# A change to a kernel

A Trainium2 kernel in Tile. Each change is traced through the code before it is run; then its result is given, and at the end why.

## The inputs

From the reference program:

~~~python
D_MODEL = 1024
BATCH = 1
SEQ = 512
DEPTH = 2
GRID_W = 64
N_META = 16
HEAD_DIM = 64
ATTN_HEADS = 8
ATTN_KV_HEADS = 2
ATTN_GROUP = ATTN_HEADS // ATTN_KV_HEADS
ATTN_WIDTH = ATTN_HEADS * HEAD_DIM
ATTN_KV_WIDTH = ATTN_KV_HEADS * HEAD_DIM
NA_HEADS = 8
NA_WIDTH = NA_HEADS * HEAD_DIM
NA_KH_MAX = 8
NA_KW = 16
Q_BLOCK = 128
ROPE_THETA = 10000.0
EPS = 1e-6
IN_SPLITS = (ATTN_WIDTH, ATTN_KV_WIDTH, ATTN_KV_WIDTH, ATTN_WIDTH,
             NA_WIDTH, NA_WIDTH, NA_WIDTH, NA_WIDTH, D_MODEL, D_MODEL)
IN_COLS = ATTN_WIDTH * 2 + ATTN_KV_WIDTH * 2 + NA_WIDTH * 4 + D_MODEL * 2
kernel_name = "hybrid_gqa_natten_gated_encoder"
_drawn_inputs = setup_inputs
def setup_inputs(seed: int = 0) -> dict:
    key = jax.random.key(seed)
    ks = jax.random.split(key, 12)
    f32 = jnp.float32
    x = jax.random.normal(ks[0], (BATCH, SEQ, D_MODEL), f32)
    meta_tokens = jax.random.normal(ks[1], (N_META, D_MODEL), f32)
    norm_g = 1.0 + 0.05 * jax.random.normal(ks[2], (DEPTH, D_MODEL), f32)
    w_in = jax.random.normal(ks[3], (DEPTH, D_MODEL, IN_COLS), f32) * D_MODEL ** -0.5
    q_norm_g = 1.0 + 0.05 * jax.random.normal(ks[4], (DEPTH, HEAD_DIM), f32)
    k_norm_g = 1.0 + 0.05 * jax.random.normal(ks[5], (DEPTH, HEAD_DIM), f32)
    na_rpb = 0.1 * jax.random.normal(ks[6], (DEPTH, NA_HEADS, 2 * NA_KH_MAX - 1, 2 * NA_KW - 1), f32)
    w_o_attn = jax.random.normal(ks[7], (DEPTH, ATTN_WIDTH, D_MODEL), f32) * ATTN_WIDTH ** -0.5
    w_o_na = jax.random.normal(ks[8], (DEPTH, NA_WIDTH, D_MODEL), f32) * NA_WIDTH ** -0.5
    w_out = jax.random.normal(ks[9], (DEPTH, D_MODEL, D_MODEL), f32) * D_MODEL ** -0.5
    final_norm_g = 1.0 + 0.05 * jax.random.normal(ks[10], (D_MODEL,), f32)
    return {"x": x, "meta_tokens": meta_tokens, "norm_g": norm_g, "w_in": w_in,
            "q_norm_g": q_norm_g, "k_norm_g": k_norm_g, "na_rpb": na_rpb,
            "w_o_attn": w_o_attn, "w_o_na": w_o_na, "w_out": w_out,
            "final_norm_g": final_norm_g}
def setup_inputs(seed=0):
    import zlib
    import numpy as np
    out = dict(_drawn_inputs(seed))
    spreads = {}
    factors = {'norm_g': 7.448, 'q_norm_g': 8.0, 'k_norm_g': 8.0, 'na_rpb': 8.0}
    for name, (base, spread) in spreads.items():
        noise = np.random.default_rng([zlib.crc32(name.encode()), seed]).standard_normal(out[name].shape)
        drawn = base * np.exp(spread * noise) if base else spread * noise
        out[name] = __import__('jax').numpy.asarray(drawn.astype(out[name].dtype))
    for name, factor in factors.items():
        out[name] = (out[name] * factor).astype(out[name].dtype)
    return out
~~~

## The kernel

This version passes the check below. Parts that the changes do not touch are left out, as marked.

~~~python
from collections import deque
from contextlib import ExitStack
import numpy as np
import concourse.bass as bass
import concourse.tile as tile
from concourse import mybir
from concourse.masks import make_identity
from concourse._compat import with_exitstack
F32 = mybir.dt.float32
F32R = mybir.dt.float32r
I32 = mybir.dt.int32
AF = mybir.ActivationFunctionType
ALU = mybir.AluOpType
AX = mybir.AxisListType
P = 128
D = 1024
KT = 8
GW, GH = 64, 8
NREAL = GW * GH
NMETA = 16
NTOK = NREAL + NMETA
HALF = NTOK // 2
NKEY = NTOK + 2 * NMETA
LAST = NTOK - P
HD = 64
EPS = 1e-6
NEG = -1e30
DEPTH = 2
GQA_AT = ({"scores": (0, 2), "transposes": (3, 4), "meta": 5, "sums": (5, 7)},
# ... lines 30 to 37 stand in the diff
NCHUNK = 58
LAG = 3
BLK = ((0, 0, 208), (208, 64, 272), (480, 208, 272), (752, 352, 208))
BLK_META = (176, 112, 112, 176)
def _window_index():
    key = list(range(192)) + [-1] * 16 + list(range(192, 320)) + [-1] * 16 + list(range(320, 512)) + [-1] * 16
    idx = np.empty((P, 960), np.int64)
    for b, (base, k0, n) in enumerate(BLK):
        for i in range(n):
            kt = key[k0 + i]
            for p in range(P):
                q = P * b + p
                c, r = q // GH, q % GH
                if kt < 0:
                    v = 466
                else:
                    kc, kr = kt // GH, kt % GH
# ... lines 55 to 58 left out
def _rope_tables():
    p = np.arange(NREAL)
    row = np.concatenate([(p % GH), np.zeros(NMETA)]).astype(np.float32)
    col = np.concatenate([(p // GH), np.zeros(NMETA)]).astype(np.float32)
# ... lines 63 to 65 left out
    cos, sin = np.cos(ang).T, np.sin(ang).T
# ... lines 67 to 70 left out
def trunk_kernel(ctx: ExitStack, tc: tile.TileContext, xT, w, gn, gf, bias, rope, out):
# ... lines 72 to 74 left out
    slots = ctx.enter_context(tc.tile_pool(name="slots", bufs=1))
    tiny = ctx.enter_context(tc.tile_pool(name="tiny", bufs=2))
# ... lines 77 to 79 left out
    ps_t = ctx.enter_context(tc.tile_pool(name="ps_t", bufs=2, space=PS))
    ps_a = ctx.enter_context(tc.tile_pool(name="ps_a", bufs=1, space=PS))
    BUFS = {"h": 16, "M": 16, "O": 8, "K": 4, "T": 2, "R": 2, "B": 9, "E": 6, "G": 8, "KB": 4, "KR": 2, "raw": 3, "whi": 4, "wlo": 4}
    def slot(tag, name, dt=F32):
        return slots.tile([P, NKEY if tag in ("KB", "KR") else NTOK], dt, tag=tag, bufs=BUFS[tag], name=name)
    def bank(pool, name, tag):
        return pool.tile([P, 512], F32, tag=tag, name=name)
    def transposed(ps, src, n=P):
# ... lines 88 to 92 left out
        for _ in range(10):
# ... lines 94 to 112 left out
    g_in = [gains[:, KT * l:KT * (l + 1)] for l in range(DEPTH)]
    g_q = [gains[:, 24 + l:25 + l] for l in range(DEPTH)]
    g_k = [gains[:, 26 + l:27 + l] for l in range(DEPTH)]
    padded = {}
    for kind, (cols, n, dt) in {"ga": (256, 1, F32R), "na": (512, 1, F32R), "mm": (NMETA, 1, F32R), "pm": (32, 1, F32)}.items():
        padded[kind] = deque(cpool.tile([P, cols], dt, name=f"{kind}{i}") for i in range(n))
        for t in padded[kind]:
            nc.gpsimd.memset(t.bitcast(F32) if dt is F32R else t, 0.0)
    def pad_tile(kind):
        padded[kind].rotate(1)
        return padded[kind][0]
    x1d = dpool.tile([NREAL, D], F32, name="x1d")
    def rows(hh):
        return slice(HD * hh, HD * hh + HD), slice(HD - HD * hh, P - HD * hh)
    split_at = {}
    def split(hi, lo, src):
        with tc.high_priority():
            split_at["hi"] = nc.scalar.copy(hi, src)
            split_at["any"] = nc.vector.tensor_sub(lo, src, hi.bitcast(F32))
    def newton(out, x, tmp):
        nc.vector.scalar_tensor_tensor(tmp, out, -0.5, out, op0=ALU.mult, op1=ALU.mult)
        nc.vector.tensor_mul(tmp, tmp, x)
        return nc.vector.scalar_tensor_tensor(out, tmp, 1.5, out, op0=ALU.add, op1=ALU.mult)
    def rsqrt(out, x):
        with tc.high_priority():
            e = minus_half.unsqueeze(2) if len(x.shape) == 3 else minus_half
            nc.gpsimd.tensor_tensor(out, x, e.to_broadcast(list(x.shape)), op=ALU.pow)
    order = []
    for l in range(DEPTH):
        cols = [QA, QA + 1, QA + 2, QA + 3, KA, VA]
        for j in range(4):
            cols += [KB + j, QB + j, VB + j, ZB + j, ZA + j]
        order += [(l, c, i) for c in cols for i in range(2)]
        if l == 0:
            order = order[1:2] + order[3:]
        for gate, wo in ((GB, WOB), (GA, WOA)):
# ... lines 149 to 156 stand in the diff
        with ExitStack() as held:
            if "load" in split_at:
                held.enter_context(tc.issue_after(split_at["load"].ins))
# ... lines 160 to 189 stand in the diff
            self.phases, self.now, self.todo, self.due, self.every = phases, 0, deque(), {}, None
        def tick(self):
            self.now += 1
            if self.every:
                self.every()
            for part in self.due.pop(self.now, ()):
                part()
            if self.todo and self.now % 4 == self.phases[l] and self.todo[0][0]():
                for after, part in self.todo.popleft()[1]():
                    if after == 0:
                        part()
                    else:
                        self.due.setdefault(self.now + after, []).append(part)
        def later(self, after, part):
            self.due.setdefault(self.now + after, []).append(part)
# ... lines 205 to 207 left out
    side_na, side_gqa = Side(NA_AT_TICK), Side(GQA_AT_TICK)
    def tick():
        side_na.tick()
        side_gqa.tick()
    def product(l, c, rhs, full, halves=(0, 1), name="pp", spans=None):
        ws = [weights(l, c, i) for i in halves]
        n = 4 * len(ws)
        for a, b in spans or (((0, HALF), (HALF, NTOK)) if full else ((0, NREAL),)):
            ps = bank(ps_p, f"{name}{l}_{c}_{a}", "pp")[:, :b - a]
            for i in range(n):
                wh, wl = (t[:, P * (i % 4):P * (i % 4 + 1)] for t in ws[i // 4])
                rh, rl = rhs[i]
                nc.tensor.matmul(ps, wh, rh[:, a:b], start=i == 0, stop=False)
                nc.tensor.matmul(ps, wh, rl[:, a:b], start=False, stop=False)
                nc.tensor.matmul(ps, wl, rh[:, a:b], start=False, stop=i == n - 1)
                if not full and i == 3 and n == 8:
                    tick()
            with tc.high_priority():
                yield ps, a, b
            tick()
    h_last = {}
    def normed(l, k, x, n):
        hi, lo = slot("h", f"hh{l}_{k}", F32R), slot("h", f"hl{l}_{k}", F32R)
        h_last["hi"] = nc.scalar.mul(hi[:, :n], x, g_in[l][:, k:k + 1])
# ... lines 232 to 240 stand in the diff
        return ss
    def token_tiles(n):
        return [P * t for t in range(4)] + ([LAST] if n > NREAL else [])
    def split_squares(ss, n, name, tag="G"):
        sh, sl = slot(tag, f"ssh{name}", F32R), slot(tag, f"ssl{name}", F32R)
        split(sh[:, :n], sl[:, :n], ss[:, :n])
        return sh, sl
    def inverse_rms(ss, n, name):
        tt = token_tiles(n)
        k = len(tt)
        sh, sl = ss
        ps = bank(ps_t, f"ms{name}", "tp")
        for t, a in enumerate(tt):
            for i, v in enumerate((sh, sl)):
                nc.tensor.matmul(ps[:, 2 * t:2 * t + 2], v[:, a:a + P], mean_d, start=i == 0, stop=i == 1)
        mx = tiny.tile([P, 5], F32, tag="mx", name=f"mx{name}")
        rx = tiny.tile([P, 5], F32, tag="rx", name=f"rx{name}")
        nc.vector.tensor_scalar_add(mx[:, :k], ps[:, :2 * k].rearrange("p (t i) -> p t i", i=2)[:, :, 0], EPS)
        rsqrt(rx[:, :k], mx[:, :k])
        return mx, rx
    pieces, xs, h, done = {}, [], [], [None, None]
    def in_order(part):
        with ExitStack() as held:
            for ins in done:
                if ins is not None:
                    held.enter_context(tc.issue_after(ins))
            part()
    def piece(c, i):
        raw = slot("K", f"rawp{c}_{i}")[:, :2 * P]
        hi, lo = (slot("O", f"w{'hl'[v]}p{c}_{i}", F32R)[:, :2 * P] for v in range(2))
        nc.sync.dma_start(raw, w[0, c][:, 2 * P * i:2 * P * (i + 1)])
        done[0] = nc.scalar.copy(hi, raw).ins
        done[1] = nc.gpsimd.tensor_sub(lo, raw, hi.bitcast(F32)).ins
        pieces[c, i] = hi, lo
    def half(c):
        weights(0, c, 1, 1)
        done[:] = split_at["weights"]
    def feature(k):
        xs.append(slot("M", f"x0_{k}"))
        nc.sync.dma_start(xs[k], xT[k])
        h.append(normed(0, k, xs[k], NTOK))
        done[0] = h_last["hi"].ins
    for part in ((piece, QA, 0), (feature, 0), (piece, QA + 1, 0), (feature, 1), (piece, QA, 1), (piece, QA + 1, 1),
# ... lines 284 to 298 stand in the diff
        first[c] = [(ps[i] if c == QA else ps[:, i, :HALF], a, b) for i, (a, b) in enumerate(ends)]
    for c, k in sorted(((c, k) for c in first for k in range(KT)), key=lambda x: (x[1] + 2 * (x[0] > QA and x[1] > 3), x[0])):
        wh, wl = (t[:, P * (k % 4):P * (k % 4 + 1)] for t in weights(0, c, k // 4, 1)) if k > 3 else (
            t[:, P * (k % 2):P * (k % 2 + 1)] for t in pieces[c, k // 2])
        for wt, rt in ((wh, 0), (wh, 1), (wl, 0)):
            for ps, a, b in first[c]:
                nc.tensor.matmul(ps, wt, h[k][rt][:, a:b], start=k == 0 and wt is wh and rt == 0,
                                 stop=k == KT - 1 and wt is wl)
    for l in range(DEPTH):
        last = l == DEPTH - 1
        full = not last
        N = NTOK if full else NREAL
        def project(c, full=full, l=l):
            return first[c] if l == 0 and c in first else product(l, c, h, full)
        cos, sin = slot("B", f"cos{l}"), slot("B", f"sin{l}")
        nc.sync.dma_start(cos, rope[0])
        nc.sync.dma_start(sin, rope[1])
        mps = ps_s.tile([P, 2, 512], F32, tag="S", name=f"mh{l}")
        def sum_squares(j, n, qh, ql):
            for i, (a, b) in enumerate(((0, HALF), (HALF, n))):
                for v in (qh, ql):
                    nc.tensor.matmul(mps[:10, i, :b - a], sel_h[j], v[:, a:b], start=j == 0 and v is qh,
# ... lines 321 to 340 stand in the diff
            hi = slot(tag, name, F32R)
            nc.scalar.copy(hi[:, :n], x[:, :n])
            lo = x.bitcast(F32R)
            eng.tensor_sub(lo[:, :n], x[:, :n], hi[:, :n].bitcast(F32))
            return hi, lo
        def move(dst, d, src, s, n):
            nc.sync.dma_start(dst[d, :n].bitcast(F32), src[s, :n].bitcast(F32))
        def stack_q(tag, name, q, n, eng):
            hi, lo = halves_of(tag, name + "b", q, n, eng)
            first = slot(tag, name + "a", F32R)
            move(first, up, hi, up, n)
            move(first, down, lo, up, n)
            move(hi, up, lo, down, n)
            return first, hi
        def stack_k(tag, name, k, n, eng):
            both = []
            for i, t in enumerate(halves_of(tag, name + "h0", k, n, eng)):
                pair = [slot(tag, f"{name}{'hl'[i]}{hh}", F32R) if hh or i else t for hh in range(2)]
                for hh in (1, 0):
                    for to in (up, down):
                        if pair[hh] is not t or to is down:
                            move(pair[hh], to, t, (up, down)[hh], n)
                both.append(pair)
            return list(zip(*both))
        def stack_soon(tag, name, k, n):
            pairs = []
            for hh, r in enumerate((up, down)):
                kh, kl = slot(tag, f"{name}h{hh}", F32R), slot(tag, f"{name}l{hh}", F32R)
                for to in (up, down):
                    if hh and to is up:
                        continue
                    nc.scalar.copy(kh[to, :n], k[r, :n])
                    nc.vector.tensor_sub(kl[to, :n], k[r, :n], kh[to, :n].bitcast(F32))
                    if hh:
                        move(kh, up, kh, down, n)
                        move(kl, up, kl, down, n)
                pairs.append((kh, kl))
            return pairs
        def score(ps, q, k, qs, ks):
            nc.tensor.matmul(ps, q[:, qs], k[0][:, ks], start=True, stop=False)
            nc.tensor.matmul(ps, q[:, qs], k[1][:, ks], start=False, stop=True)
        rbc = slot("R", f"rbc{l}")
        st = {}
        def norm_split():
            st["ss"] = split_squares(total["ss"], NTOK, f"{l}")
        def norm_root():
            st["mx"], st["rx"] = inverse_rms(st["ss"], NTOK, f"{l}")
        def norm_spread():
            ps = bank(ps_t, f"rb{l}", "tp")
            for t in range(4):
                nc.tensor.transpose(ps[:, P * t:P * (t + 1)], st["rx"][:, t:t + 1].to_broadcast([P, P]), ident)
            nc.scalar.copy(rbc[:, :NREAL], ps)
            ps = bank(ps_t, f"rbm{l}", "tp")
# ... lines 394 to 417 stand in the diff
            nc.vector.tensor_copy(f, st["r3"][:, t, c].rearrange("p t (n h) -> p (t n) h", h=2).unsqueeze(3)
                                  .to_broadcast([P, n, 2, HD]))
            return f.rearrange("p n h d -> p n (h d)")
        def head_means():
            st["msb"] = slot("G", f"msb{l}")
            nc.scalar.copy(st["msb"][:10].rearrange("p (i t) -> p i t", i=2), mps[:10, :, :HALF])
        def head_roots():
            ps = bank(ps_a, f"mt{l}", "avn")
            for t, a in enumerate(token_tiles(NTOK)):
                nc.tensor.transpose(ps[:, 10 * t:10 * t + 10], st["msb"][:10, a:a + P], ident[:10, :10])
            mh = tiny.tile([P, 50], F32, tag="mh", bufs=1, name=f"mh{l}")
            rh = tiny.tile([P, 50], F32, tag="rh", bufs=1, name=f"rh{l}")
            m3, st["r3"] = (t.rearrange("p (t c) -> p t c", t=5) for t in (mh, rh))
            p3 = ps[:, :50].rearrange("p (t c) -> p t c", t=5)
            e3 = st["mx"].unsqueeze(2).to_broadcast([P, 5, 10])
            nc.vector.scalar_tensor_tensor(m3, e3, EPS, p3, op0=ALU.mult, op1=ALU.add)
            rsqrt(st["r3"][:, :, 8:10], m3[:, :, 8:10])
            r, x = (t[:, :, 0:8] for t in (st["r3"], m3))
            tm = tiny.tile([P, 5, 8], F32, tag="tmh", bufs=1, name=f"tmh{l}")
            nc.vector.tensor_scalar(r.bitcast(I32), x.bitcast(I32), -0.5, float(0x5f3759df), op0=ALU.mult, op1=ALU.add)
            with tc.issue_after(newton(r, x, tm).ins):
                st["fk"] = pair_factors(slice(0, 4), slice(8, 10), 4, "k")
                st["fm"] = pair_factors(slice(4, 5), slice(8, 10), 1, "km")
            for _ in range(2):
                newton(r, x, tm)
            st["r8"] = tiny.tile([P, 4, 8], F32, tag="r8", name=f"r8_{l}")
            nc.vector.tensor_scalar_mul(st["r8"], r[:, 0:4], 0.125)
        def keys_scaled():
            ps = bank(ps_t, f"rk{l}", "tp")
            for t in range(4):
                nc.tensor.transpose(ps[:, P * t:P * (t + 1)], st["fk"][:, t], ident)
            nc.vector.tensor_mul(k[:, :NREAL], k[:, :NREAL], ps)
            ps = bank(ps_t, f"rkm{l}", "tp")
            nc.tensor.transpose(ps[:, :P], st["fm"][:, 0], ident)
            nc.vector.tensor_mul(k[:, NREAL:], k[:, NREAL:], ps[:, P - NMETA:P])
            KA2.extend(stack_soon("K", f"KA{l}", k, NTOK))
        def meta_queries():
            ps = bank(ps_t, f"rqm{l}", "tp")
            qm = tiny.tile([P, 4, NMETA], F32, tag="qm", bufs=1, name=f"qm{l}")
# ... lines 457 to 459 left out
            nc.vector.tensor_mul(qm, qmeta, ps.rearrange("p (j t) -> p j t", j=4)[:, :, P - NMETA:])
            t = tiny.tile([P, 2, 2, 32], F32R, tag="Q2m", bufs=1, name=f"Q2m{l}")
            for hh in range(2):
                r, o = rows(hh)
                src = qm[r].rearrange("p (v j) t -> p v (j t)", v=2)
                nc.vector.tensor_copy(t[r, :, hh], src)
                nc.vector.tensor_sub(t[o, :, hh], src, t[r, :, hh].bitcast(F32))
            Q2m.extend(t[:, v].rearrange("p h t -> p (h t)") for v in range(2))
        KA2, Q2m, started = [], [], []
        for after, part in zip(NORM_AT[l]["heads"], (head_means, head_roots, keys_scaled, meta_queries,
                                                  lambda: started.append(1))):
            if full or part is not meta_queries:
                side_gqa.later(after, part)
# ... lines 473 to 479 stand in the diff
            ps = bank(ps_t, f"vt{name}", "tp")
            for i, (u, a, _) in enumerate(tiles):
                nc.tensor.transpose(ps[:n, P * i:P * (i + 1)], v[:, a:a + n], ident)
            u, e = tiles[0][0], len(tiles)
            src = ps[:n, :P * e].rearrange("p (t h d) -> p t h d", t=e, h=2)
            split(out[:n, u:u + e, :, 0], out[:n, u:u + e, :, 1], src)
            if n == 32:
                for p in (slice(0, 16), slice(64, P)):
                    nc.gpsimd.memset(out[p, u].rearrange("p h s d -> p (h s d)").bitcast(F32), 0.0)
# ... lines 489 to 494 stand in the diff
        def silu_gate(tag, c, name):
            t, th = slot(tag, name), slot(tag, name + "t")
            for ps, a, b in project(c):
                nc.vector.scalar_tensor_tensor(t[:, a:b], ps, 0.5, rbc[:, a:b], op0=ALU.mult, op1=ALU.mult)
                nc.scalar.activation(th[:, a:b], t[:, a:b], AF.Tanh)
            nc.vector.scalar_tensor_tensor(t[:, :N], th[:, :N], 1.0, t[:, :N], op0=ALU.add, op1=ALU.mult)
            return t
        def combine(tag, o, hh, av, c0, n):
            r, q = rows(hh)
            t = slot(tag, f"cmb{nc.next_id()}")
            nc.scalar.copy(t[r, :n], av[q, :n])
            nc.vector.tensor_add(o[r, c0:c0 + n], av[r, :n], t[r, :n])
        def gated(tag, o, gate, name):
            hi, lo = slot(tag, name + "h", F32R), slot(tag, name + "l", F32R)
            nc.vector.tensor_mul(o[:, :N], o[:, :N], gate[:, :N])
            split(hi[:, :N], lo[:, :N], o[:, :N])
            return hi, lo
        def rows2(v):
            return v.rearrange("p s d -> p (s d)")
        def split_down(t, tp, rows, a, b):
            with tc.high_priority():
                nc.scalar.copy(t[:rows, a:b], tp)
                nc.vector.tensor_sub(t[rows:2 * rows, a:b], tp, t[:rows, a:b].bitcast(F32))
        zgate, oa, o_t = {}, [None] * 4, {}
        def softmax(q, qs, kv, n, scale, name):
            S = ps_s.tile([P, 2, 512], F32, tag="S", name=f"S{name}")
            for i in range(2):
                score(S[:n, i, :HALF], q, KA2[kv], qs, slice(HALF * i, HALF * (i + 1)))
            st = tiny.tile([P, 4], F32, tag="st", bufs=6, name=f"st{name}")
            p = slot("M", f"P{name}")
            with tc.high_priority():
                nc.vector.tensor_reduce(st[:n, 0:1], S[:n, :, :HALF], axis=AX.XY, op=ALU.max, negate=True)
                nc.vector.tensor_scalar_mul(st[:n, 1:2], st[:n, 0:1], scale)
                nc.scalar.activation(p[:n].rearrange("p (i k) -> p i k", i=2), S[:n, :, :HALF], AF.Exp,
                                     bias=st[:n, 1:2], scale=scale, accum_out=st[:n, 2:3])
# ... lines 530 to 532 left out
        def global_unit(kv, parts, n, name, done):
# ... lines 534 to 536 left out
            def scores(i):
                q, qs, scale = parts[i]
                c["p"].append(softmax(q, qs, kv, n, scale, f"{name}_{i}"))
            def transposes(kt):
                tp = bank(ps_t, f"pt{name}_{kt}", "tp")
                for i in range(per):
                    for t, p in enumerate(c["p"]):
                        o = width * i + n * t
                        transposed(tp[:, o:o + n], p[:n, P * (kt + i):P * (kt + i + 1)], n)
                th, tl = slot("G", f"pth{name}_{kt}", F32R), slot("G", f"ptl{name}_{kt}", F32R)
                split(th[:, :width * per], tl[:, :width * per], tp[:, :width * per])
                for i in range(per):
                    for v in (th, tl):
                        c["t"].append((VA2[:, kt + i, kv], v[:, width * i:width * (i + 1)]))
            def meta_transposes():
                tp = bank(ps_t, f"ptm{name}", "tp")
                for t, p in enumerate(c["p"]):
                    transposed(tp[:32, n * t:n * t + n], p[:n, NTOK - 32:NTOK], n)
                tm = pad_tile("ga")
                split_down(tm, tp[:32, :width], 32, 0, width)
                c["t"].append((VA2[:, 4, kv], tm[:, :width]))
            def sums(first, last):
                if first == 0:
                    c["av"] = bank(ps_a, f"av{name}", "avg")[:, :width]
                for i in range(first, last):
                    nc.tensor.matmul(c["av"], rows2(c["t"][i][0]), c["t"][i][1], start=i == 0, stop=i == 8)
                if last == 9:
                    done(c["av"])
            steps = [(at, lambda i=i: scores(i)) for i, at in zip(range(len(parts)), GQA_AT[l]["scores"])]
            n_t = 4 // per
            for i, (at, then) in enumerate(zip(GQA_AT[l]["transposes"][:n_t], GQA_AT[l]["sums"][-n_t:])):
                steps.append((at, lambda kt=per * i: transposes(kt)))
                f = 2 * per * (i + 1)
                steps.append((then, lambda a=2 * per * i, b=f + (f == 8): sums(a, b)))
# ... lines 571 to 580 stand in the diff
                o_t[j] = slot("T", f"oa{l}_{j}")
            combine("G", o_t[j], hh, av, 256 * i, 256)
            if hh == 1 and i == 1:
                oa[j] = gated("O", o_t[j], zgate[j], f"oa{l}_{j}")
        def start_meta(kv):
            for j in (2 * kv, 2 * kv + 1):
                if j not in o_t:
                    o_t[j] = slot("T", f"oa{l}_{j}")
            return global_unit(kv, [(Q2m[kv], slice(0, 64), 0.125)], 64, f"m{l}_{kv}", lambda av: meta_done(kv, av))
        def start_unit(hd, i):
            parts = [(Q2[hd], slice(P * t, P * (t + 1)), st["r8"][:, t, hd:hd + 1]) for t in (2 * i, 2 * i + 1)]
            return global_unit(hd // 4, parts, P, f"{l}_{hd}_{i}", lambda av: unit_done(hd, i, av))
        for hd in range(8):
            if full and hd % 4 == 1:
                side_gqa.todo.append((lambda started=started: started, lambda kv=hd // 4: start_meta(kv)))
            for i in range(2):
                ok = (lambda started=started: started) if (hd % 2, i) != (1, 1) else (lambda j=hd // 2: j in zgate)
                side_gqa.todo.append((ok, lambda hd=hd, i=i: start_unit(hd, i)))
        ob, kvq, zb = [None] * 4, {}, {}
        def windowed_head(hd):
            j, hh, nm = hd // 2, hd % 2, f"{l}_{hd}"
            c = {}
            def prepare():
                c["bias"] = slots.tile([P, 960], F32, tag="bias", bufs=2, name=f"bias{nm}")
                nc.sync.dma_start(c["bias"], bias[l, hd])
                c["k"], c["q"] = kvq[j]["k2"][hh], kvq[j]["q2"][hh]
            def scores():
                S = ps_s.tile([P, 2, 512], F32, tag="S", name=f"Sb{nm}")
                st = tiny.tile([P, 3, 4], F32, tag="stb", bufs=3, name=f"stb{nm}")
# ... lines 610 to 613 left out
                for b, (base, k0, n) in enumerate(BLK):
                    i, c0 = b // 2, base - 480 * (b // 2)
                    score(S[:, i, c0:c0 + n], c["q"], c["k"], slice(P * b, P * (b + 1)), slice(k0, k0 + n))
                for b, (base, k0, n) in enumerate(BLK):
                    i, c0 = b // 2, base - 480 * (b // 2)
                    with tc.high_priority():
                        nc.vector.tensor_tensor_reduce(pb[b], S[:, i, c0:c0 + n], c["bias"][:, base:base + n], -1.0, 3e38,
                                                       ALU.add, ALU.min, st[:, 0, b:b + 1])
# ... lines 622 to 669 left out
            def sums():
                VB2, o = kvq[j]["v2"], kvq[j]["o"]
                av = bank(ps_a, f"avb{nm}", "avn")
# ... lines 673 to 681 left out
                if full:
                    av = bank(ps_t, f"avbm{nm}", "tp")
# ... lines 684 to 738 left out
        def merge_half(m, t, c, br, out, spans=None):
            for ps, a, b in product(l, c + m // 2, br, full, (m % 2,), f"y{m % 2}", spans):
# ... lines 741 to 743 left out
        for m in range(8 + LAG):
            if m < 8:
                gates[m] = merge_gate(GB, m)
            if m == LAG - 1:
                side_na.finish()
            if m >= LAG:
                mb.append(slot("B", f"mb{l}_{m - LAG}"))
                for _ in merge_half(m - LAG, gates[m - LAG], WOB, ob, mb[m - LAG]):
                    pass
        mixed = []
        for m in range(8 + LAG):
            if m < 8:
                gates[m] = merge_gate(GA, m)
            if m == LAG - 1:
                side_gqa.finish()
            if m >= LAG:
                ma = slot("G", f"ma{l}_{m - LAG}")
                hi, lo = slot("M", f"mxh{l}_{m}", F32R), slot("M", f"mxl{l}_{m}", F32R)
                end = m == 7 + LAG
                for a, b in merge_half(m - LAG, gates[m - LAG], WOA, oa, ma):
                    if (end and full) or b == N:
                        a = a if end else 0
# ... lines 766 to 773 stand in the diff
        for m in range(8):
            while len(xr) < min(8, m + 3):
                xr.append(slot("G", f"xr{l}_{len(xr)}"))
                nc.sync.dma_start(xr[-1], xT[len(xr) - 1])
            x = xr[m]
            for ps, a, b in product(l, WOUT + m, mixed, full):
                nc.vector.scalar_tensor_tensor(x[:, a:b], ps, 0.5, x[:, a:b], op0=ALU.mult, op1=ALU.add)
            xt = slot("O", f"xt{m}")[:, :NREAL]
            nc.vector.transpose(xt, x[:, :NREAL])
            for i in range(4):
                side_gqa.later(28 + 2 * m + i, lambda m=m, a=32 * i, xt=xt: nc.sync.dma_start(
                    x1d.rearrange("(b i) f -> i b f", i=32)[:, :, P * m + a:P * m + a + 32],
# ... lines 786 to 793 stand in the diff
        for t in range(4):
            xs[f, t] = slot("G", f"xf{f}_{t}")[:, :D // 2]
            in_turn(xs[f, t], x1d[P * t:P * (t + 1), cols])
        gb.append(slot("E", f"gb{f}")[:, :D // 2])
# ... lines 798 to 804 stand in the diff
        for t in range(4):
# ... lines 806 to 812 stand in the diff
                nc.tensor.matmul(ps, ml, wh, start=False, stop=kt == KT - 1)
            end = f == 1 and t == 3
            with tc.high_priority():
                for i, (a, b) in enumerate(((0, D // 4), (D // 4, D // 2)) if end else ((0, D // 2),)):
                    nc.vector.scalar_tensor_tensor(x[:, a:b], ps[:, a:b], 0.5, x[:, a:b], op0=ALU.mult, op1=ALU.add)
                    sq = slot("B", f"sqf{f}_{t}_{i}")
                    nc.scalar.activation(sq[:, a:b], x[:, a:b], AF.Square, accum_out=acc[:, t, f + i:f + i + 1])
                    nc.vector.tensor_scalar(ms[:, t:t + 1], acc[:, t, f + i:f + i + 1], 1.0 / D, ms[:, t:t + 1] if f else EPS,
# ... lines 821 to 823 left out
            else:
                rsqrt(rx[:, t:t + 1], ms[:, t:t + 1])
                with tc.high_priority():
                    nc.scalar.mul(xs[0, t], xs[0, t], rx[:, t:t + 1])
                    nc.scalar.dma_start(out[P * t:P * (t + 1), :D // 2], xs[0, t])
                    nc.vector.scalar_tensor_tensor(x, x, rx[:, t:t + 1], gb[1], op0=ALU.mult, op1=ALU.mult)
                    nc.sync.dma_start(out[P * t:P * (t + 1), D // 2:], x)
    side_gqa.finish()
def kernel(x, meta_tokens, norm_g, w_in, q_norm_g, k_norm_g, na_rpb, w_o_attn, w_o_na, w_out, final_norm_g):
# ... lines 833 to 836 left out
    x, meta_tokens, norm_g, w_in, q_norm_g, k_norm_g, na_rpb, w_o_attn, w_o_na, w_out, final_norm_g = (
        np.asarray(a) for a in (x, meta_tokens, norm_g, w_in, q_norm_g, k_norm_g, na_rpb, w_o_attn, w_o_na,
                                w_out, final_norm_g))
    xr = x[0].reshape(GH, GW, D).transpose(2, 1, 0).reshape(D, NREAL)
    xT = np.concatenate([xr, meta_tokens.T], axis=1).reshape(KT, P, NTOK)
    wi = w_in.reshape(DEPTH, KT, P, 42, P).transpose(0, 3, 2, 1, 4)
    wa = w_o_attn.reshape(DEPTH, 4, P, 4, 2, P).transpose(0, 3, 2, 4, 1, 5).reshape(DEPTH, 4, P, KT, P)
# ... lines 844 to 849 stand in the diff
        + [np.concatenate([k_norm_g[l]] * 2)[:, None] for l in range(DEPTH)], axis=1)
    tab = np.concatenate([na_rpb.reshape(DEPTH, 8, 15 * 31),
                          np.broadcast_to(np.array([NEG, 0.0], np.float32), (DEPTH, 8, 2))], axis=2)
    bias = tab[:, :, _window_index()]
    rope = np.stack(_rope_tables())
    gf = np.broadcast_to(final_norm_g, (P, D))
    ins = {"xT": xT, "w": w, "gains": gains, "gf": gf, "bias": bias, "rope": rope}
    nc = _bacc.Bacc("TRN2", target_bir_lowering=False, num_devices=1)
    arrays, aps = {}, {}
    for name, a in ins.items():
        a = np.ascontiguousarray(a)
        arrays[f"in_{name}_dram"] = a
        aps[name] = nc.dram_tensor(f"in_{name}_dram", a.shape, _mybir.dt.from_np(a.dtype), kind="ExternalInput").ap()
    out = nc.dram_tensor("out_0_dram", (NREAL, D), _mybir.dt.float32, kind="ExternalOutput").ap()
    with _tile.TileContext(nc) as tc:
        trunk_kernel(tc, aps["xT"], aps["w"], aps["gains"], aps["gf"], aps["bias"], aps["rope"], out)
    r = _run(nc, [arrays], core_ids=[0])
    got = r.results[0]["out_0_dram"].reshape(GW, GH, D).transpose(1, 0, 2).reshape(1, NREAL, D)
    return np.ascontiguousarray(got)
~~~

## The check

Each version is built for the chip and then run in the instruction-level simulator with its race detector on. The run must end, and the outputs must be finite and agree with the reference within bounds. A version can fail by a data race, a semaphore race, a deadlock, NaN or inf, wrong values, a read of memory that it has not written, or a refusal by the build. The simulator fills memory that was never written with NaN and refuses most reads of bytes that still belong to an earlier tile. Tile gives a tile its slot at its first write; tiles of one tag take their slots in the order in which the code first writes them, while other ready work may be reordered; a deadlock over slots is found when the kernel is built. The race detector takes semaphore waits and drains, with what follows from them, as order. Queue order serves between TensorE's matmuls and transposes, except in the row-tile case below; on another engine it does not order a compute instruction's write after an earlier compute instruction's read, whatever the distance. It also counts as data races, when nothing orders them, two engines on one PSUM bank and 32-partition quadrant, reads included; two matmuls from different row tiles of one tiling mode into one bank and quadrant; and two Pool instructions in which different Q7 cores both read or both write the same 16 partitions, the cores being counted from each operand's start partition. A wait on an engine's compute instruction covers its earlier compute instructions. Most reads of SBUF or PSUM bytes last written under another tensor's name are refused, padding included.

## Change 1, to the kernel above

~~~diff
--- before.py
+++ after.py
@@ -30,8 +30,8 @@
           {"scores": (0, 1), "transposes": (3, 6), "meta": 6, "sums": (5, 7)})
 NA_AT = ({"stages": (0, 2, 5, 5, 5, 7), "values": (3, 4, 6)},
          {"stages": (0, 2, 4, 5, 5, 7), "values": (3, 4, 5)})
-NORM_AT = ({"tokens": (1, 4, 6), "squares": (2, 2, 2, 3, 2), "heads": (2, 3, 5, 8, 6), "values": (1, 3)},
-           {"tokens": (1, 3, 5), "squares": (2, 2, 2, 3, 2), "heads": (2, 3, 5, 8, 6), "values": (1, 3)})
+NORM_AT = ({"tokens": (1, 4, 7), "squares": (2, 2, 2, 3, 2), "heads": (2, 3, 5, 7, 6), "values": (1, 4)},
+           {"tokens": (1, 3, 5), "squares": (2, 2, 2, 3, 2), "heads": (2, 3, 5, 7, 6), "values": (1, 4)})
 GQA_AT_TICK, NA_AT_TICK = (0, 0), (1, 1)
 QA, KA, VA, ZA, QB, KB, VB, ZB, GA, GB = 0, 4, 5, 6, 10, 14, 18, 22, 26, 34
 WOA, WOB, WOUT = 42, 46, 50
@@ -149,8 +149,7 @@
             for m in range(8 + LAG):
                 order += [(l, gate + m, 0), (l, gate + m, 1)] if m < 8 else []
                 order += [(l, wo + (m - LAG) // 2, (m - LAG) % 2)] if m >= LAG else []
-        order += [(l, WOUT + m, i) for m in range(8) for i in range(2)]
-    KEEP = ["K"] * 4 + ["KB"] * 3 + ["T"] * 2 + ["O"] * 7
+        order += [(l, WOUT + m, i) for m in range(8) for i in range(2)] if l < DEPTH - 1 else []
     place = {key: i for i, key in enumerate(order)}
     ready = []
     def in_turn(dst, src):
@@ -160,30 +159,32 @@
             split_at["load"] = nc.sync.dma_start(dst, src)
     def weights(l, c, half, ahead=3):
         for l_, c_, i in order[len(ready):place[l, c, half] + ahead]:
-            name, u = f"{l_}_{c_}_{i}", 2 * (c_ - WOUT) + i
-            kept = l_ == DEPTH - 1 and c_ >= WOUT
-            tag = ("raw", "raw", "raw", "whi", "wlo", "whi", "wlo")[u % 7] if kept else "raw"
-            raw = slots.tile([P, 4 * P], F32, tag=tag, bufs=BUFS[tag], name="raw" + name)
-            if kept:
-                c0, kt = WOUT + 4 * (u // KT), u % KT
-                in_turn(raw.rearrange("p (c n) -> p c n", c=4),
-                        w[l_, c0:c0 + 4, :, P * kt:P * (kt + 1)].rearrange("c p n -> p c n"))
-            else:
-                nc.sync.dma_start(raw, w[l_, c_][:, 4 * P * i:4 * P * (i + 1)])
-            hi, lo = (slots.tile([P, 4 * P], F32R, tag="whi", bufs=BUFS["whi"], name="whi" + name),
-                      slots.tile([P, 4 * P], F32R, tag="wlo", bufs=BUFS["wlo"], name="wlo" + name)) if not kept else (
-                slot(tag, name + tag, F32R)[:, :4 * P] for tag in ("h", KEEP[u]))
+            name = f"{l_}_{c_}_{i}"
+            raw = slots.tile([P, 4 * P], F32, tag="raw", bufs=BUFS["raw"], name="raw" + name)
+            nc.sync.dma_start(raw, w[l_, c_][:, 4 * P * i:4 * P * (i + 1)])
+            hi, lo = (slots.tile([P, 4 * P], F32R, tag=tag, bufs=BUFS[tag], name=tag + name) for tag in ("whi", "wlo"))
             cast = nc.scalar.copy(hi, raw)
-            eng = nc.vector if kept and u in (3, 5, 7) else nc.gpsimd
-            sub = eng.tensor_sub(lo, raw, hi.bitcast(F32))
-            if kept and u > 2:
-                tc.add_manual_dep(sub.ins, split_at["any"].ins.name,
-                                  mybir.DependencyInfo(mybir.DependencyClass.Sync, mybir.DependencyReason.DATA))
+            sub = nc.gpsimd.tensor_sub(lo, raw, hi.bitcast(F32))
             split_at["weights"] = cast.ins, sub.ins
-            if eng is nc.gpsimd:
-                split_at["pool"] = sub.ins
             ready.append((hi, lo))
         return ready[place[l, c, half]]
+    LOAD = ["KR", "KR", "bias", "bias", "KB", "T", "T", "raw"]
+    KEEP = ["K"] * 4 + ["KB"] * 3 + ["R"] + ["O"] * 8
+    last_raw, last_w = {}, {}
+    def last_load(us):
+        for u in us:
+            tag = LOAD[u % KT]
+            t = slots.tile([P, 960 if tag == "bias" else 4 * P], F32, tag=tag, bufs=2 if tag == "bias" else BUFS[tag],
+                           name=f"rawl{u}") if tag in ("raw", "bias") else slot(tag, f"rawl{u}")
+            last_raw[u] = t[:, :4 * P]
+            in_turn(last_raw[u], w[DEPTH - 1, WOUT + u % KT][:, 4 * P * (u // KT):4 * P * (u // KT + 1)])
+    def last_split(us):
+        for u in us:
+            hi, lo = (slot(tag, f"wl{u}{tag}", F32R)[:, :4 * P] for tag in ("h", KEEP[u]))
+            cast = nc.scalar.copy(hi, last_raw[u])
+            sub = nc.gpsimd.tensor_sub(lo, last_raw[u], hi.bitcast(F32))
+            split_at["weights"] = cast.ins, sub.ins
+            last_w[u] = hi, lo
     l = 0
     class Side:
         def __init__(self, phases):
@@ -232,9 +233,12 @@
         h_last["lo"] = nc.vector.scalar_tensor_tensor(lo[:, :n], x, g_in[l][:, k:k + 1], hi[:, :n].bitcast(F32),
                                                       op0=ALU.mult, op1=ALU.subtract)
         return hi, lo
+    def squared(first, x, n, name):
+        sq = slot("R" if first else "G", f"sq{name}")
+        h_last["square"] = nc.scalar.activation(sq[:, :n], x, AF.Square)
+        return sq
     def add_squares(ss, x, n, name, eng):
-        sq = slot("R" if ss is None else "G", f"sq{name}")
-        h_last["square"] = nc.scalar.activation(sq[:, :n], x, AF.Square)
+        sq = squared(ss is None, x, n, name)
         if ss is None:
             return sq
         eng.tensor_add(ss[:, :n], ss[:, :n], sq[:, :n])
@@ -284,15 +288,19 @@
                  (feature, 2), (feature, 3), (half, QA), (feature, 4), (half, QA + 1), (feature, 5), (feature, 6), (feature, 7)):
         in_order(lambda: part[0](*part[1:]))
     def input_squares(ks):
-        for k in ks:
-            total["ss"] = add_squares(total["ss"], xs[k], NTOK, f"0_{k}", nc.vector)
-    total = {"ss": None}
+        return [squared(k == 0, xs[k], NTOK, f"0_{k}") for k in ks]
+    def sum_up(sqs):
+        for sq in sqs:
+            nc.vector.tensor_add(total["ss"], total["ss"], sq)
+    total, late = {}, []
     with tc.issue_after(h_last["hi"].ins), tc.issue_after(h_last["lo"].ins):
-        input_squares(range(3))
+        total["ss"], *sqs = input_squares(range(3))
+        sum_up(sqs)
     with tc.issue_after(h_last["square"].ins):
         weights(0, QA + 2, 1, 1)
     with tc.issue_after(split_at["weights"][0]):
-        input_squares((3, 4, 5, 6))
+        sum_up(input_squares((3, 4)))
+        late.append(input_squares((5, 6)))
     first, ends = {}, ((0, HALF), (HALF, NTOK))
     for c, ps in ((QA, [bank(ps_p, f"pp0_{QA}_{a}", "pp")[:, :HALF] for a, _ in ends]),
                   (QA + 1, ps_s.tile([P, 2, 512], F32, tag="S", name=f"pp0_{QA + 1}"))):
@@ -321,20 +329,24 @@
                                      stop=j == 4 and v is ql, skip_group_check=True)
         def rotated(c, g, full, name):
             n, j = NTOK if full else NREAL, c - QA
-            q, sq, sh = slot("E", f"{name}{l}_{c}"), slot("G", f"{name}s{l}_{c}"), slot("G", f"{name}r{l}_{c}")
+            q, sq = slot("E", f"{name}{l}_{c}"), slot("G", f"{name}s{l}_{c}")
             qh, ql = slot("G", f"{name}h{l}_{c}", F32R), slot("G", f"{name}l{l}_{c}", F32R)
             for ps, a, b in project(c, full):
                 nc.scalar.mul(q[:, a:b], ps, g)
                 nc.scalar.activation(qh[:, a:b], ps, AF.Square)
                 evac["last"] = nc.scalar.activation(sq[:, a:b], ps, AF.Square)
             with tc.high_priority():
-                nc.vector.tensor_sub(ql[:, :n], sq[:, :n], qh[:, :n].bitcast(F32))
+                evac["low"] = nc.vector.tensor_sub(ql[:, :n], sq[:, :n], qh[:, :n].bitcast(F32))
             side_gqa.later(NORM_AT[l]["squares"][j], lambda: sum_squares(j, n, qh, ql))
-            nc.vector.stream_shuffle(sh[:, :n], q[:, :n], [(i + 16) % 32 for i in range(32)])
-            nc.vector.tensor_mul(sh[:, :n], sh[:, :n], sin[:, :n])
-            nc.vector.tensor_mul(q[:, :n], q[:, :n], cos[:, :n])
-            nc.vector.tensor_add(q[:, :n], q[:, :n], sh[:, :n])
-            return q
+            def rotate():
+                sh = slot("G", f"{name}r{l}_{c}")
+                nc.vector.stream_shuffle(sh[:, :n], q[:, :n], [(i + 16) % 32 for i in range(32)])
+                nc.vector.tensor_mul(sh[:, :n], sh[:, :n], sin[:, :n])
+                nc.vector.tensor_mul(q[:, :n], q[:, :n], cos[:, :n])
+                nc.vector.tensor_add(q[:, :n], q[:, :n], sh[:, :n])
+                if full and name == "q":
+                    nc.gpsimd.tensor_copy(qmeta[:, j], q[:, NREAL:])
+            return q, rotate
         evac = {}
         up, down = slice(0, HD), slice(HD, P)
         def halves_of(tag, name, x, n, eng):
@@ -394,24 +406,33 @@
             nc.tensor.transpose(ps[:, :P], st["rx"][:, 4:5].to_broadcast([P, P]), ident)
             nc.scalar.copy(rbc[:, NREAL:], ps[:, P - NMETA:P])
         Q2, qmeta = [None] * 8, tiny.tile([P, 4, NMETA], F32, tag="qmt", bufs=1, name=f"qmt{l}")
-        def stack_pair(j, q):
+        def stack_pair(j):
             with tc.issue_after(evac["last"].ins):
-                Q2[2 * j:2 * j + 2] = stack_q("M", f"Q2{l}_{j}", q, NREAL, nc.vector)
-        q = None
+                Q2[2 * j:2 * j + 2] = stack_q("M", f"Q2{l}_{j}", qs[j], NREAL, nc.vector)
+        qs, turn = [], None
         for j in range(4):
-            q, before = rotated(QA + j, g_q[l], full, "q"), q
-            if j:
-                stack_pair(j - 1, before)
+            q, rotate = rotated(QA + j, g_q[l], full, "q")
+            qs.append(q)
+            with tc.issue_after(evac["low"].ins):
+                if l == 0 and j < 2:
+                    sum_up(late[j])
+                if l == 0 and j == 0:
+                    turn = rotate
+                    with tc.issue_after(evac["last"].ins):
+                        late.append(input_squares((7,)))
+                else:
+                    if turn:
+                        turn()
+                    turn = None
+                    rotate()
+            if j > 1:
+                stack_pair(j - 2)
             if j == 0:
-                if l == 0:
-                    with tc.issue_after(evac["last"].ins):
-                        input_squares((7,))
                 for after, part in zip(NORM_AT[l]["tokens"], (norm_split, norm_root, norm_spread)):
                     side_gqa.later(after, part)
-            if full:
-                nc.gpsimd.tensor_copy(qmeta[:, j], q[:, NREAL:])
-        k = rotated(KA, g_k[l], True, "k")
-        stack_pair(3, q)
+        k, rotate = rotated(KA, g_k[l], True, "k")
+        rotate()
+        stack_pair(2)
         def pair_factors(t, c, n, name):
             f = slot("G", f"pf{name}{l}") if n > 1 else tiny.tile([P, P], F32, tag="pf", bufs=1, name=f"pf{name}{l}")
             f = f[:, :P * n].rearrange("p (n h d) -> p n h d", n=n, h=2)
@@ -473,7 +494,7 @@
         def scaled(tag, c, name, full):
             t = slot(tag, name)
             for ps, a, b in project(c, full):
-                nc.vector.tensor_mul(t[:, a:b], ps, rbc[:, a:b])
+                evac["v"] = nc.vector.tensor_mul(t[:, a:b], ps, rbc[:, a:b])
             return t
         def values(v, out, tiles, name):
             n = tiles[0][2]
@@ -489,6 +510,8 @@
             if n < P:
                 nc.scalar.copy(out[n:2 * n, u:u + e], out[:n, u:u + e].bitcast(F32))
         v = scaled("E", VA, f"va{l}", True)
+        with tc.issue_after(evac["v"].ins):
+            stack_pair(3)
         VA2 = tiny.tile([P, 5, 2, 2, HD], F32R, tag="VA2", bufs=1, name=f"VA2{l}")
         side_gqa.later(NORM_AT[l]["values"][0], lambda v=v, VA2=VA2: values(v, VA2, [(t, P * t, P) for t in range(4)], f"a{l}"))
         side_gqa.later(NORM_AT[l]["values"][1], lambda v=v, VA2=VA2: values(v, VA2, [(4, NTOK - 32, 32)], f"am{l}"))
@@ -571,10 +594,15 @@
             steps.append((GQA_AT[l]["meta"], meta_transposes))
             return sorted(steps, key=lambda x: x[0])
         def meta_done(kv, av):
-            for jj in range(2):
-                for hh in range(2):
-                    c = 32 * hh + 16 * jj
-                    combine("G", o_t[2 * kv + jj], hh, av[:, c:c + 16], NREAL, NMETA)
+            t = slot("G", f"cmb{nc.next_id()}")
+            for hh in range(2):
+                r, q = rows(hh)
+                nc.scalar.copy(t[r, :2 * NMETA], av[q, 2 * NMETA * hh:2 * NMETA * (hh + 1)])
+            for hh in range(2):
+                r, q = rows(hh)
+                for jj in range(2):
+                    c = 2 * NMETA * hh + NMETA * jj
+                    nc.vector.tensor_add(o_t[2 * kv + jj][r, NREAL:], av[r, c:c + NMETA], t[r, NMETA * jj:NMETA * (jj + 1)])
         def unit_done(hd, i, av):
             j, hh = hd // 2, hd % 2
             if j not in o_t:
@@ -766,8 +794,10 @@
                         nc.vector.tensor_add(ma[:, a:b], ma[:, a:b], mb[m - LAG][:, a:b])
                         split(hi[:, a:b], lo[:, a:b], ma[:, a:b])
                 mixed.append((hi, lo))
-                if last and m == 6 + LAG:
-                    weights(l, WOUT + 2, 0, 1)
+                if last and m > 7:
+                    last_split(((0, 1, 2), (3, 4, 5), (6, 7))[m - 8])
+            if last and m == 4:
+                last_load(range(KT))
         if last:
             break
         h, total["ss"], xr = [], None, []
@@ -786,8 +816,7 @@
                     xt[a:a + 32].rearrange("i (b j) -> i b j", j=32)))
             h.append(normed(l + 1, m, x, N))
             total["ss"] = add_squares(total["ss"], x, N, f"{l + 1}_{m}", nc.gpsimd if m < 7 else nc.vector)
-    weights(l, WOUT + 3, 1, 1)
-    behind = split_at["hi"].ins, split_at["weights"][1], split_at["pool"]
+    behind = split_at["hi"].ins, split_at["any"].ins, split_at["weights"][1]
     xs, gb = {}, []
     for f in range(2):
         cols = slice(D // 2 * f, D // 2 * (f + 1))
@@ -798,7 +827,8 @@
         in_turn(gb[f], gf[:, cols])
         if f == 0:
             with tc.issue_after(behind[0]), tc.issue_after(behind[1]), tc.issue_after(behind[2]):
-                weights(l, WOUT + 7, 1, 1)
+                last_load(range(KT, 2 * KT))
+                last_split(range(KT, 2 * KT))
     sums = tiny.tile([P, 50], F32, tag="mh", bufs=1, name="sums")
     acc, ms, rx = sums[:, :12].rearrange("p (t i) -> p t i", i=3), sums[:, 12:16], sums[:, 16:20]
     for f in range(2):
@@ -806,7 +836,7 @@
             x = xs[f, t]
             ps = bank(ps_p, f"pf{f}_{t}", "pp")
             for kt in range(KT):
-                wh, wl = weights(l, WOUT + (KT * f + kt) // 2, kt % 2, 1)
+                wh, wl = last_w[KT * f + kt]
                 mh, ml = (v[:, P * t:P * (t + 1)] for v in mixed[kt])
                 nc.tensor.matmul(ps, mh, wh, start=kt == 0, stop=False)
                 nc.tensor.matmul(ps, mh, wl, start=False, stop=False)
@@ -844,6 +874,7 @@
     wb = w_o_na.reshape(DEPTH, 4, P, 4, 2, P).transpose(0, 3, 2, 4, 1, 5).reshape(DEPTH, 4, P, KT, P)
     wo = w_out.reshape(DEPTH, KT, P, KT, P).transpose(0, 3, 2, 1, 4)
     w = np.concatenate([wi, wa, wb, wo], axis=1).reshape(DEPTH, NCHUNK, P, KT * P)
+    w[DEPTH - 1, WOUT:] = w_out[DEPTH - 1].reshape(KT, P, D)
     gains = np.concatenate(
         [norm_g[l].reshape(KT, P).T for l in range(DEPTH)] + [final_norm_g.reshape(KT, P).T]
         + [np.concatenate([q_norm_g[l]] * 2)[:, None] for l in range(DEPTH)]
~~~

### Trace

1. The diff in order.
 - `NORM_AT`: layer 0 tokens (1,4,6)→(1,4,7); both layers heads 8→7 and values 3→4.
 - `order`/`weights`: layer 1's WOUT chunks leave the streamed list; the kept branch goes.
 - `LOAD`, `KEEP`, `last_load`, `last_split`: new users of tags KR, bias, KB, T, raw, h, K, R, O.
 - `squared`/`sum_up`/`late`: input squares (tags R, G) are summed later.
 - `rotated`: returns `rotate`, which allocates `sh` (G) late and writes `qmeta`.
 - `stack_pair`: runs one product later, the last after VA.
 - `scaled`: records `evac["v"]`.
 - `meta_done`: one `t` (G) for four combines.
 - Tail: `last_load`, `last_split` and `last_w` replace `weights`; the host rewrites `w[1, WOUT:]`.

2. Is every due part of `NORM_AT[0]` still traced before its readers? The token parts are registered at `j == 0` by `side_gqa.later(after, part)`, due at `self.now + after`. `now` starts at 0 and changes only in `tick()`, which the printed code calls only from `product`. For l = 0, `project` returns `first[c]` when `c in first`, and `first` holds QA and QA+1. Those two projections are lists of already issued PSUM pieces and tick nothing. So at j = 0 `now` is 0, and the parts fall due at ticks 1, 4 and 7.

3. Ticks by product in layer 0. `full` is True, so the spans are (0,264) and (264,528), and the mid-product tick (`if not full and i == 3`) is off. Each span yields, the consumer's loop body runs, and the generator resumes into one `tick()`.
 - QA+2: ticks 1, 2. `norm_split` comes at 1, the first square sums at 2.
 - QA+3: ticks 3, 4. `norm_root` comes at 4.
 - KA, by `rotated(KA, g_k[l], True, "k")`: ticks 5, 6. Nothing from the tokens list comes at 6 now; the old value 6 put `norm_spread` exactly here.
 - VA, by `v = scaled("E", VA, ...)`: the first span yields at `now` = 6, and its body runs before tick 7.

4. What does that body read? `evac["v"] = nc.vector.tensor_mul(t[:, a:b], ps, rbc[:, a:b])` with a, b = 0, 264. The tile is `rbc = slot("R", f"rbc{l}")`. Its only writers are in `norm_spread`: `nc.scalar.copy(rbc[:, :NREAL], ps)` and `nc.scalar.copy(rbc[:, NREAL:], ps[:, P - NMETA:P])`. That part runs inside tick 7, after this multiply has been traced. Between KA's end and the VA loop the printed lines only define functions, register heads at `now` = 6 (due 8, 9, 11, 13, 12), and run `rotate` and `stack_pair(2)`; none ticks and none writes `rbc`.

5. Could scheduling repair the order? Dependencies follow trace order. The multiply comes first, so the later copies become a write after that read, never its producer. A tile gets its slot at its first write, and `rbc0` has none at this point. Reordering ready work cannot turn the later copy into the source of an earlier read. 264 columns × 128 partitions of VA are thus scaled by a tile without contents. The second span (264,528) comes after tick 7 and would be right.

6. Does layer 1 have the same hole? There tokens stay (1,3,5). With `full` False, each Q product has one span and two ticks, one in the middle and one after the yield. QA+1 to QA+3 supply six ticks after registration, so `norm_spread` precedes KA. That layer closes.

7. Heads: `started` is due 6 after registration and `meta_queries` 7. Could `start_meta` index an empty `Q2m`? The queue pops at most one unit every four ticks, and hd = 0 puts two units ahead of `start_meta`. With `started` at tick 12, the pops come at 12, 16 and 20, while `Q2m` is filled at 13. This closes.

8. `late` and G slots. `late[0]` is the pair for features 5 and 6, summed at j = 0; `late[1]` is feature 7, appended at j = 0 and summed at j = 1, both before tick 1 reads `total["ss"]`. When tick 1 traces `norm_split`, the live G tiles are qh0, ql0, qh1, ql1, qh2, sq2, ssh, ssl: 8 of 8. Tick 2 runs the first `sum_squares`, which releases two before ql2 is written. It fits.

9. `rotate` at j = 0 is held in `turn` and run at j = 1, before its own; `qmeta[:, j]` uses the `j` of its own `rotated` call. `stack_pair` reads `qs[0]`, `qs[1]`, `qs[2]`, `qs[3]` after their rotations. Closed.

10. `meta_done`: for hh = 0, `t[r, :32]` takes `av[q, 0:32]`, and the adds use columns 0 and 16; for hh = 1 the columns are 32 and 48 against `t` 0 and 16. These are the old sums. One PSUM input per vector add is legal by the Trainium skill's PSUM page.

11. Final weights. Host chunk `WOUT + kt` becomes rows kt·128.. of `w_out[1]`, and columns 512·f.. give `last_w[8f + kt]`, a [128,512] operand with matching contraction rows. `last_load(range(8))` at m = 4 follows both `finish()` calls, so KR, bias, KB and T users are already traced. Splits at m = 8, 9, 10 take 0–2, 3–5, 6–7, after the last `h` product at m = 7. The h tag gets 16 tiles for 16 slots, and O gets 8 after `oa`'s last reader. KB sees rawl4, three low halves, then rawl12, which waits only for split 4, traced earlier. No slot cycle shows.

12. Weighing: the only fault found is in steps 3 to 5, and it is met on every schedule, early in layer 0: VA's first span multiplies by `rbc0` before anything has written it. The expected first failure is a read of memory never written. A build refusal of the slotless read is the nearest alternative, and NaN downstream would only be its consequence.

Verdict before the run: it reads memory that it has not written, or goes out of bounds (chance of passing: 4 in 100).

### Result

The version read memory that it had not written, or went out of bounds.

~~~text
RuntimeError: Attempt to read data for sbuf tensor rbc0_345 (id: 74) accessed memory that's uninitialized
~~~

## Trying a fix

Steps 3 to 5 found it: `rbc0_345` is layer 0's `rbc`. VA's columns 0 to 264 are multiplied at `now` = 6, before `norm_spread`, due at 7, writes them. Restoring 6 puts that part in KA's last tick and leaves VA's projection unchanged.

~~~diff
--- before.py
+++ after.py
@@ -31,5 +31,5 @@
 NA_AT = ({"stages": (0, 2, 5, 5, 5, 7), "values": (3, 4, 6)},
          {"stages": (0, 2, 4, 5, 5, 7), "values": (3, 4, 5)})
-NORM_AT = ({"tokens": (1, 4, 7), "squares": (2, 2, 2, 3, 2), "heads": (2, 3, 5, 7, 6), "values": (1, 4)},
+NORM_AT = ({"tokens": (1, 4, 6), "squares": (2, 2, 2, 3, 2), "heads": (2, 3, 5, 7, 6), "values": (1, 4)},
            {"tokens": (1, 3, 5), "squares": (2, 2, 2, 3, 2), "heads": (2, 3, 5, 7, 6), "values": (1, 4)})
 GQA_AT_TICK, NA_AT_TICK = (0, 0), (1, 1)
~~~

`norm_root` at tick 4 supplies `rx`; `norm_spread` at 6 then writes all 528 columns of `rbc0` before VA reads them. It takes no G slot and uses `ps_t` as before the change. Layer 1 is untouched. What remains is a fault hidden so far in the new final weight loads, the late squares or the slot order; the recount of their tags shows none, so a pass is likely. Chance of passing: 84 in 100.

The patched version passed the check.

The pass confirms that, with 6, `rbc0` is written before VA's first span, and that the change's other lines hold beside it; no run tested one of those lines alone, and the patched version was not run on a chip. The patch cures the fault. It gives up only layer 0's one-tick delay of `norm_spread`. A 5 in the same place would also trace it before VA, untried.

## Why change 1 failed

The deciding rule comes from the code, with the order in which Tile traces accesses: a copy traced later is no producer for an earlier read. Before the change, layer 0's third token number was 6, which put `norm_spread` between KA's second span and VA's first multiply. A chip would be harmed too (not run): by the code, 264 columns of VA would be scaled by whatever the slot held.

The trace in hindsight. Step 3 decided it; steps 4 and 5 complete it. Recounted, their numbers hold. Step 8 has a false count: "Tick 2 runs the first `sum_squares`, which releases two". Both j = 0 and j = 1 register at `now` = 0 with 2, so tick 2 runs two calls and four tiles lose their last reader; the fit still stands. Step 11's "after the last `h` product at m = 7" rests on `merge_gate`, which is left out. The first result settles that the read, not a build refusal, is what fails. The patched version keeps the weight loading, `late` and `meta_done` as written in the change, so its pass shows that they hold together in this check.

To carry over. When a due number of a deferred part is raised, count the ticks from its registration to the first trace of each reader, remembering which products tick nothing and that a span is consumed before its tick.
